# A change to a kernel

A Trainium2 kernel in Tile for eight cores. Each change is traced through the code before it is run; then its result is given, and at the end why.

## The reference

~~~python
import jax, jax.numpy as jnp
from jax import lax
import numpy as np
D_MODEL = 1024
BATCH = 1
SEQ = 2048
DEPTH = 1
D_MIX = D_MODEL
D_MLSTM = D_MIX // 2
D_CONV = D_MIX - D_MLSTM
N_MLSTM_HEADS = 4
HEAD_DIM = D_MLSTM // N_MLSTM_HEADS
N_CONV_GROUPS = 4
CONV_GROUP_DIM = D_CONV // N_CONV_GROUPS
CONV_WIDTH = 31
QK_CONV_WIDTH = 4
CHUNK = 128
D_FF = 4 * D_MODEL
EPS = 1e-6
D_IN_PROJ = 4 * D_MLSTM + 2 * N_MLSTM_HEADS + 2 * D_CONV
kernel_name = "hybrid_mlstm_conformerconv_sqrelu_sandwich"
def rms_norm(x, w):
    xf = x.astype(jnp.float32)
    y = xf * lax.rsqrt(jnp.mean(xf * xf, axis=-1, keepdims=True) + EPS)
    return (y * w.astype(jnp.float32)).astype(x.dtype)
def causal_depthwise_conv(x, w, b):
    width, ch = w.shape
    y = lax.conv_general_dilated(
        x, w[:, None, :].astype(x.dtype), window_strides=(1,), padding=((width - 1, 0),),
        dimension_numbers=("NWC", "WIO", "NWC"), feature_group_count=ch)
    return y + b.astype(x.dtype)
def mlstm_chunkwise(q, k, v, i_pre, f_pre):
    B, H, S, dh = q.shape
    nc = S // CHUNK
    def to_chunks(t):
        t = t.reshape((B, H, nc, CHUNK) + t.shape[3:])
        return jnp.moveaxis(t, 2, 0)
    q = q * (dh ** -0.5)
    log_f = jax.nn.log_sigmoid(f_pre)
    b_cum = jnp.cumsum(to_chunks(log_f), axis=-1)
    causal = jnp.tril(jnp.ones((CHUNK, CHUNK), dtype=bool))
    def step(carry, xs):
        C, n, m = carry
        qc, kc, vc, li, bc = xs
        inter = bc + m[..., None]
        D = bc[..., :, None] - bc[..., None, :] + li[..., None, :]
        D = jnp.where(causal, D, -jnp.inf)
        m_row = jnp.maximum(inter, jnp.max(D, axis=-1))
        w_inter = jnp.exp(inter - m_row)
        P = jnp.einsum("bhld,bhsd->bhls", qc, kc) * jnp.exp(D - m_row[..., None])
        num = w_inter[..., None] * jnp.einsum("bhld,bhde->bhle", qc, C) + jnp.einsum("bhls,bhse->bhle", P, vc)
        den = w_inter * jnp.einsum("bhld,bhd->bhl", qc, n) + jnp.sum(P, axis=-1)
        h = num / jnp.maximum(jnp.abs(den), jnp.exp(-m_row))[..., None]
        b_last = bc[..., -1]
        g = b_last[..., None] - bc + li
        m_new = jnp.maximum(b_last + m, jnp.max(g, axis=-1))
        decay = jnp.exp(b_last + m - m_new)
        wk = jnp.exp(g - m_new[..., None])[..., None] * kc
        C_new = decay[..., None, None] * C + jnp.einsum("bhsd,bhse->bhde", wk, vc)
        n_new = decay[..., None] * n + jnp.sum(wk, axis=-2)
        return (C_new, n_new, m_new), h
    init = (jnp.zeros((B, H, dh, dh), jnp.float32), jnp.zeros((B, H, dh), jnp.float32),
            jnp.zeros((B, H), jnp.float32))
    xs = (to_chunks(q), to_chunks(k), to_chunks(v), to_chunks(i_pre), b_cum)
    _, h = lax.scan(step, init, xs)
    return jnp.moveaxis(h, 0, 2).reshape(B, H, S, dh)
def setup_float32(seed: int = 0) -> dict:
    key = jax.random.key(0)
    ks = jax.random.split(key, 20)
    f32 = jnp.float32
    def gain(k, shape):
        return (1.0 + 0.1 * jax.random.normal(k, shape)).astype(f32)
    def dense(k, shape, fan_in):
        return (jax.random.normal(k, shape) * fan_in ** -0.5).astype(f32)
    f_bias = jnp.linspace(3.0, 6.0, N_MLSTM_HEADS)[None, :] + 0.1 * jax.random.normal(ks[4], (DEPTH, N_MLSTM_HEADS))
    i_bias = 0.1 * jax.random.normal(ks[5], (DEPTH, N_MLSTM_HEADS))
    return {
        "x": jax.random.normal(ks[0], (BATCH, SEQ, D_MODEL), f32),
        "pre_mix_norm_w": gain(ks[1], (DEPTH, D_MODEL)),
        "w_in": dense(ks[2], (DEPTH, D_MODEL, D_IN_PROJ), D_MODEL),
        "qk_conv_w": dense(ks[3], (DEPTH, QK_CONV_WIDTH, 2 * D_MLSTM), QK_CONV_WIDTH),
        "qk_conv_b": (0.02 * jax.random.normal(ks[6], (DEPTH, 2 * D_MLSTM))).astype(f32),
        "gate_bias": jnp.concatenate([i_bias, f_bias], axis=-1).astype(f32),
        "mlstm_norm_w": gain(ks[7], (DEPTH, D_MLSTM)),
        "conv_w": dense(ks[8], (DEPTH, CONV_WIDTH, D_CONV), CONV_WIDTH),
        "conv_b": (0.02 * jax.random.normal(ks[9], (DEPTH, D_CONV))).astype(f32),
        "conv_norm_w": gain(ks[10], (DEPTH, D_CONV)),
        "conv_norm_b": (0.02 * jax.random.normal(ks[11], (DEPTH, D_CONV))).astype(f32),
        "w_out": dense(ks[12], (DEPTH, D_MIX, D_MODEL), D_MIX),
        "post_mix_norm_w": gain(ks[13], (DEPTH, D_MODEL)),
        "pre_mlp_norm_w": gain(ks[14], (DEPTH, D_MODEL)),
        "w_ff1": dense(ks[15], (DEPTH, D_MODEL, D_FF), D_MODEL),
        "w_ff2": dense(ks[16], (DEPTH, D_FF, D_MODEL), D_FF),
        "post_mlp_norm_w": gain(ks[17], (DEPTH, D_MODEL)),
    }
def reference_float32(x, pre_mix_norm_w, w_in, qk_conv_w, qk_conv_b, gate_bias, mlstm_norm_w, conv_w, conv_b,
              conv_norm_w, conv_norm_b, w_out, post_mix_norm_w, pre_mlp_norm_w, w_ff1, w_ff2, post_mlp_norm_w):
    B, S, _ = x.shape
    H, dh = N_MLSTM_HEADS, HEAD_DIM
    for layer in range(DEPTH):
        h_in = rms_norm(x, pre_mix_norm_w[layer])
        proj = jnp.einsum("bsd,de->bse", h_in, w_in[layer])
        o1 = 2 * D_MLSTM
        o2 = o1 + D_MLSTM
        o3 = o2 + D_MLSTM
        o4 = o3 + 2 * H
        o5 = o4 + D_CONV
        qk_raw, v_raw, o_pre, gates, conv_val, conv_gate = (
            proj[..., :o1], proj[..., o1:o2], proj[..., o2:o3], proj[..., o3:o4], proj[..., o4:o5], proj[..., o5:])
        qk = jax.nn.silu(causal_depthwise_conv(qk_raw, qk_conv_w[layer], qk_conv_b[layer]))
        q, k = qk[..., :D_MLSTM], qk[..., D_MLSTM:]
        gates = gates.astype(jnp.float32) + gate_bias[layer].astype(jnp.float32)
        i_pre = jnp.transpose(gates[..., :H], (0, 2, 1))
        f_pre = jnp.transpose(gates[..., H:], (0, 2, 1))
        def heads(t):
            return jnp.transpose(t.reshape(B, S, H, dh), (0, 2, 1, 3)).astype(jnp.float32)
        h_tilde = mlstm_chunkwise(heads(q), heads(k), heads(v_raw), i_pre, f_pre)
        mu = jnp.mean(h_tilde, axis=-1, keepdims=True)
        var = jnp.mean(jnp.square(h_tilde - mu), axis=-1, keepdims=True)
        h_norm = (h_tilde - mu) * lax.rsqrt(var + EPS)
        h_norm = jnp.transpose(h_norm, (0, 2, 1, 3)).reshape(B, S, D_MLSTM)
        y_mlstm = (jax.nn.sigmoid(o_pre.astype(jnp.float32)) * h_norm
                   * mlstm_norm_w[layer].astype(jnp.float32)).astype(x.dtype)
        u = conv_val * jax.nn.sigmoid(conv_gate)
        u = causal_depthwise_conv(u, conv_w[layer], conv_b[layer])
        uf = u.astype(jnp.float32).reshape(B, S, N_CONV_GROUPS, CONV_GROUP_DIM)
        mu_c = jnp.mean(uf, axis=-1, keepdims=True)
        var_c = jnp.mean(jnp.square(uf - mu_c), axis=-1, keepdims=True)
        uf = ((uf - mu_c) * lax.rsqrt(var_c + EPS)).reshape(B, S, D_CONV)
        uf = uf * conv_norm_w[layer].astype(jnp.float32) + conv_norm_b[layer].astype(jnp.float32)
        y_conv = jax.nn.silu(uf).astype(x.dtype)
        y = jnp.einsum("bse,ed->bsd", jnp.concatenate([y_mlstm, y_conv], axis=-1), w_out[layer])
        x = x + rms_norm(y, post_mix_norm_w[layer])
        h2 = rms_norm(x, pre_mlp_norm_w[layer])
        a = jax.nn.relu(jnp.einsum("bsd,df->bsf", h2, w_ff1[layer]))
        m_out = jnp.einsum("bsf,fd->bsd", a * a, w_ff2[layer])
        x = x + rms_norm(m_out, post_mlp_norm_w[layer])
    return x
_drawn_inputs = setup_float32
def setup_float32(seed=0):
    import zlib
    import numpy as np
    out = dict(_drawn_inputs(seed))
    spreads = {}
    factors = {'qk_conv_b': 4.72, 'conv_norm_b': 4.86}
    for name, (base, spread) in spreads.items():
        noise = np.random.default_rng([zlib.crc32(name.encode()), seed]).standard_normal(out[name].shape)
        drawn = base * np.exp(spread * noise) if base else spread * noise
        out[name] = __import__('jax').numpy.asarray(drawn.astype(out[name].dtype))
    for name, factor in factors.items():
        out[name] = (out[name] * factor).astype(out[name].dtype)
    return out
def setup_inputs():
    return {k: jnp.asarray(v).astype(jnp.bfloat16) for k, v in setup_float32(0).items()}
def reference(**inputs):
    out = reference_float32(**{k: v.astype(jnp.float32) for k, v in inputs.items()})
    return jax.tree.map(lambda v: v.astype(jnp.bfloat16), out)
~~~

## The kernel

This version passes the check below. Parts that the changes do not touch are left out, as marked.

~~~python
import math
import numpy as np
import concourse.bass as bass
from concourse import mybir
from concourse.expressions import smax
from concourse.libnrt import PhysicalAddress
from concourse.replica_groups import get_dma_mask_from_physical, logical_to_physical_core_id
BF = mybir.dt.bfloat16
F32 = mybir.dt.float32
A = mybir.AluOpType
AF = mybir.ActivationFunctionType
ET = mybir.EngineType
EPS = 1e-6
GROUPS = [list(range(8))]
LNS = math.log(128.0 ** -0.5)
def input_shard_spec():
    return {}
def _bf16_table():
    t = np.zeros((128, 864), np.float32)
    t[:, 0:128] = np.eye(128)
    s = np.arange(128)
    t[:, 224:352] = np.where(s[:, None] > s[None, :], -1e30, 0.0)
    for h in range(4):
        for k in (h, 32 + h, 64 + h):
            t[k, 352 + 128 * h:352 + 128 * (h + 1)] = 1.0
    t[:, 128:192] = (s[:, None] % 64 == np.arange(64)[None, :])
    t[:, 192:224] = (s[:, None] % 32 == np.arange(32)[None, :])
    return t
def _rank_table():
    t = np.zeros((8, 128, 48), np.float32)
    for r in range(8):
        t[r, :, 0] = 1.0 if r > 0 else 0.0
        t[r, :, 8:16] = (np.arange(8) < r)[None, :]
        t[r, :, 16:24] = np.where(np.arange(8) < r, 0.0, -1e30)[None, :]
        for q in range(3):
            for h in range(4):
                t[r, 32 * q + h, 32 + 4 * q + h] = 1.0
        t[r, :, 24:28] = (np.arange(128)[:, None] == np.arange(4)[None, :])
    return t.reshape(8 * 128, 48)
def kernel(tc, ins, outs):
    nc = tc.nc
    out = outs[0]
    V, S, P, T = nc.vector, nc.scalar, nc.gpsimd, nc.tensor
# ... lines 44 to 57 left out
    ):
        sb = tc.alloc_tile_pool(name="act1", bufs=1)
        def mm(name, shape=(128, 512)):
            return pmm.tile(list(shape), F32, tag="mm", name=name)
        warm = cst.tile([128, 8], F32, name="warm")
        V.memset(warm[:], 0.0)
        S.activation(warm[:, 0:1], warm[:, 1:2], AF.Softplus)
        wz = wk.tile([128, 512], BF, tag="jk", bufs=2, name="wz")
        V.memset(wz[:], 0.0)
        cw = cst.tile([32, 512], BF, name="cw")
        V.memset(cw[:], 0.0)
        halfc = cst.tile([128, 8], F32, name="halfc")
        V.memset(halfc[:], -0.5)
        pid = nc.sync.partition_id()
        xt = [sb.tile([128, 1024], BF, name=f"x{j}") for j in range(2)]
        xh = sb.tile([32, 1024], BF, name="xh")
# ... lines 74 to 76 left out
        rt = cst.tile([128, 48], F32, name="rt")
        nc.sync.dma_start(out=rt[:], in_=rt_d[bass.ds(pid * 128, 128), :])
        bi = cst.tile([128, 224], BF, name="bi")
        P.dma_start(out=bi[:], in_=bt_d[:, 0:224])
        ident, eye2, eye32 = bi[:, 0:128], bi[:, 128:192], bi[:, 192:224]
        def vec(nm):
            src = ins[nm][0]
            return src.rearrange("t (k p) -> (t k) p", p=128) if nm == "qk_conv_w" else src.rearrange("(k p) -> k p", p=128)
        vra = cst.tile([48, 128], BF, name="vra")
        vrb = cst.tile([24, 128], BF, name="vrb")
        for nm, o, n in (("pre_mix_norm_w", 0, 8), ("qk_conv_b", 8, 8), ("qk_conv_w", 16, 32)):
            P.dma_start(out=vra[o:o + n, :], in_=vec(nm))
        P.dma_start(out=cw[0:31, :], in_=ins["conv_w"][0])
        wg = cst.tile([128, 8, 8], BF, name="wg")
        nc.sync.dma_start(out=wg[:], in_=w_in[:, :, 2048:2056])
        def wload(src):
            t = wts.tile([128, 8, 512] if src.shape[1] == 8 else [128, 4, 1024], BF, tag="w", name="w")
            nc.sync.dma_start(out=t[:], in_=src)
            return t
        w_k = wload(w_in[:, :, 512:1024])
        gb = cst.tile([4, 2], BF, name="gb")
        nc.sync.dma_start(out=gb[:], in_=ins["gate_bias"][0].rearrange("(g h) -> h g", g=2))
        bt = cst.tile([128, 640], BF, name="bt")
        nc.sync.dma_start(out=bt[:], in_=bt_d[:, 224:864])
        maskneg = bt[:, 0:128]
        def sel(h):
            return bt[:, 128 + 128 * h:256 + 128 * h]
# ... lines 104 to 106 left out
        w_q = wload(w_in[:, :, 0:512])
# ... lines 108 to 110 left out
        def pw_half(out_, in_, n=1):
            P.tensor_tensor(out_, in_, halfc[0:in_.shape[0], 0:n], A.pow)
        pwm = mm("pwm")
        for _ in range(10):
            T.matmul(pwm[:], wz[:, 0:128], wz[:], start=True, stop=True)
        hA = sb.tile([128, 5, 290], BF, name="hA")
        hB = sb.tile([128, 3, 290], BF, name="hB")
        def hT(k, a, b):
            return hA[:, k, a:b] if k < 5 else hB[:, k - 5, a:b]
        vt = cst.tile([128, 48], F32, name="vt")
        vt2 = cst.tile([128, 24], F32, name="vt2")
# ... lines 122 to 126 left out
        def pn_sq(i):
            t, p, _ = xs[i]
            ss = wk.tile([128, 2], F32, tag="ss", bufs=3, name="ss")
            jk = wk.tile([128, 512], BF, tag="jk", bufs=2, name="jk")
            jk2 = wk.tile([128, 512], BF, tag="jk2", bufs=1, name="jk2")
            S.activation(jk[0:p, :], t[:, 0:512], AF.Square, scale=1.0 / 32, accum_out=ss[0:p, 0:1])
            V.scalar_tensor_tensor(jk2[0:p, :], t[:, 512:1024], 1.0 / 1024, t[:, 512:1024], A.mult, A.mult, accum_out=ss[0:p, 1:2])
            ms = wk.tile([128, 2], F32, tag="ms", bufs=3, name="ms")
# ... lines 135 to 139 left out
        def pn_x(i):
            t, p, _ = xs[i]
            xq = wk.tile([128, 1024], BF, tag="xn", name="xq")
            V.tensor_scalar(xq[0:p, :], t[:], msq[i][0:p, 1:2], None, A.mult)
            xqs.append(xq)
        def pn_t(i):
            _, p, _ = xs[i]
            tp = ptp.tile([128, 5, 128], BF, tag="tp", name="tp")
            tq = pmm.tile([128, 3, 128], BF, tag="mm", name="tq")
            for k in range(8):
                dst = tp[:, k, 0:p] if k < 5 else tq[:, k - 5, 0:p]
                T.transpose(dst, xqs[i][0:p, 128 * k:128 * (k + 1)], bi[0:p, 0:p])
            tps.append((tp, tq))
        def pn_e(i):
            _, p, off = xs[i]
            for k in range(5, 8):
                S.activation(hB[:, k - 5, off:off + p], tps[i][1][:, k - 5, 0:p], AF.Copy, scale=pmw[:, k:k + 1])
            V.tensor_tensor(hA[:, :, off:off + p], tps[i][0][:, :, 0:p], pmw[:, 0:5].unsqueeze(2).to_broadcast([128, 5, p]), A.mult)
        pn_sq(0)
        pn_sq(1)
        pv = ptp.tile([128, 1024], BF, tag="tp", name="pv")
# ... lines 161 to 174 left out
        w2c = cst.tile([128, 16, 8], BF, name="w2c")
        S.activation(w2c[:], pw[:], AF.Copy, scale=0.5)
        WD = cst.tile([128, 16, 8, 32], BF, name="WD")
        def wd(g):
            P.tensor_tensor(WD[:, 4 * g:4 * g + 4].rearrange("p a b c -> p (a b) c"), eye32.unsqueeze(1).to_broadcast([128, 32, 32]),
                            w2c[:, 4 * g:4 * g + 4].rearrange("p a b -> p (a b)").unsqueeze(2).to_broadcast([128, 32, 32]), A.mult)
        I4 = rt[0:4, 24:28]
        S12 = rt[0:68, 32:44]
        gbf = cst.tile([4, 2], F32, name="gbf")
        gbn = cst.tile([4, 1], F32, name="gbn")
        zer = sb.tile([4, 256], F32, name="zer")
# ... lines 186 to 188 left out
        pay = sb.tile([128, 4, 130], BF, name="pay")
        P.memset(pay[:], 0.0)
        R = sb.tile([128, 256], BF, name="R")
        P.memset(R[:], 0.0)
        va = sb.tile([128, 2, 4, 130], BF, name="va")
        P.memset(va[:, :, :, 128:130], 1.0)
        u = sb.tile([128, 4, 290], BF, name="u")
        P.memset(u[:, :, 288:290], 0.0)
        US = sb.tile([128, 16, 266], BF, name="US")
        ones4 = cst.tile([4, 128], F32, name="ones4")
        P.memset(ones4[:], 1.0)
        lns = cst.tile([128, 1], F32, name="lns")
        P.memset(lns[:], LNS)
        def row(name, n=256):
            return sb.tile([4, n], F32, name=name)
# ... lines 204 to 211 left out
        stk = sb.tile([68, 256], F32, name="stk")
        P.memset(stk[:], 0.0)
        stk2 = sb.tile([68, 256], F32, name="stk2")
# ... lines 215 to 223 left out
        gpay = sb.tile([4, 2], F32, name="gpay")
        P.tensor_tensor(gpay[:, 0:1], mm_[:, 255:256], nb[:, 255:256], A.subtract)
        P.tensor_scalar(gpay[:, 1:2], nb[:, 255:256], -1.0, None, A.mult)
        gev = sb.tile([4, 8, 2], F32, name="gev")
        every = sb.tile([128, 8, 520], BF, name="every")
        r1, r2 = row("r1"), row("r2")
        hi, mi = sb.tile([4, 256], BF, name="hi"), sb.tile([4, 256], BF, name="mi")
# ... lines 231 to 237 left out
        def qk_mm(w, h, ch, eng):
            ps = mm("pqk")
            for k in range(8):
                T.matmul(ps[:, 0:259], w[:, k, 128 * h:128 * (h + 1)], hT(k, 29, 288), start=(k == 0), stop=(k == 7))
            z = wk.tile([128, 256], F32, tag="z", bufs=6, name="z")
            S.activation(z[:], ps[:, 0:256], AF.Identity, scale=qcw[:, ch:ch + 1], bias=qcb[:, ch:ch + 1])
            for j in range(1, 4):
                eng.scalar_tensor_tensor(z[:], ps[:, j:j + 256], qcw[:, 8 * j + ch:8 * j + ch + 1], z[:], A.mult, A.add)
            return z
        kT = sb.tile([128, 4, 256], BF, name="kT")
        qT = sb.tile([128, 4, 256], BF, name="qT")
        zk = [qk_mm(w_k, h, 4 + h, V) for h in range(4)]
        wd(0)
        for c in range(2):
            ps = mm("pv_")
            for k in range(8):
                T.matmul(ps[:], hT(k, 32 + 128 * c, 160 + 128 * c), w_v[:, k, :], start=(k == 0), stop=(k == 7))
            if c == 0:
                for h in range(2):
                    S.activation(kT[:, h, :], zk[h][:], AF.Silu)
            S.copy(va[:, c, :, 0:128], ps[:].rearrange("p (h e) -> p h e", h=4))
        for h in range(2, 4):
            S.activation(kT[:, h, :], zk[h][:], AF.Silu)
        pc = mm("pc")
        for c in range(2):
            T.matmul(pc[:, 8 * c:8 * c + 8], stk[0:36, 128 * c:128 * c + 128], S12[0:36, 0:8], start=True, stop=True)
        pv2 = ptp.tile([128, 1024], BF, tag="tp", name="pv2")
        T.transpose(pv2[:, 0:24], vrb[:], bi[0:24, 0:24])
        acol = sb.tile([128, 2, 8], F32, name="acol")
        V.tensor_copy(acol[:].rearrange("p a b -> p (a b)"), pc[:, 0:16])
        S.copy(vt2[:], pv2[:, 0:24])
        kw = sb.tile([128, 2, 4, 128], BF, name="kw")
        for c in range(2):
            tp = ptp.tile([128, 8, 128], BF, tag="tp", name="tpk")
            for h in range(4):
                T.transpose(tp[:, h, :], kT[:, h, 128 * c:128 * c + 128], ident)
            V.tensor_tensor(kw[:, c, :, :], tp[:, 0:4, :], acol[:, c, 4:8].unsqueeze(2).to_broadcast([128, 4, 128]), A.mult)
        zq = [qk_mm(w_q, h, h, V) for h in range(2)]
        for hp in range(2):
            ps = mm("pst")
            for h2 in range(2):
                h = 2 * hp + h2
                for c in range(2):
                    T.matmul(ps[:, 129 * h2:129 * h2 + 129], kw[:, c, h, :], va[:, c, h, 0:129], start=(c == 0), stop=(c == 1))
            S.copy(pay[:, 2 * hp:2 * hp + 2, 0:129], ps[:, 0:258].rearrange("p (h e) -> p h e", h=2))
        zq += [qk_mm(w_q, h, h, V) for h in range(2, 4)]
        for h in range(4):
            S.activation(qT[:, h, :], zq[h][:], AF.Silu)
        with tc.collective(replica_groups=GROUPS, shared_outs=[gev[:], every[:]], sems=2) as cc:
            i0 = cc.remote_dma_broadcast_einops(gev[:], gpay[:], remote_sem=cc.sems[0], repeat="R p f -> S p R f")
            i1 = cc.remote_dma_broadcast_einops(every[:], pay[:].rearrange("p h e -> p (h e)"), remote_sem=cc.sems[1], repeat="R p f -> S p R f")
            cc.wait_inc(cc.sems[0], i0, acquire=[gev[:]])
            wd(1)
            cc.wait_inc(cc.sems[1], i1, acquire=[every[:]])
        wd(2)
        wd(3)
        def vg(g):
            pga, pva = mm("pga"), mm("pva")
            for (ps, w) in ((pga, w_ga), (pva, w_va)):
                for k in range(8):
                    T.matmul(ps[:, 0:288], w[:, k, 128 * g:128 * (g + 1)], hT(k, 0, 288), start=(k == 0), stop=(k == 7))
            th = wk.tile([128, 288], BF, tag="th", name="th")
            S.activation(th[:], pga[:, 0:288], AF.Tanh, scale=0.5)
            V.scalar_tensor_tensor(u[:, g, 0:288], th[:], 1.0, pva[:, 0:288], A.add, A.mult)
        uD = nc.dram_tensor("u_shift", [2, 256, 290], BF)
        w_ou = [wload(w_out[:, :, 512 * i:512 * (i + 1)]) for i in range(2)]
        def shift(g):
            d = uD[g // 2]
            nc.sync.dma_start(out=d.rearrange("(g p) t -> p g t", p=128), in_=u[:, g:g + 2, :])
            for s in range(4):
                nc.sync.dma_start(out=US[32 * s:32 * s + 32, 4 * g:4 * g + 8, :], in_=d.rearrange("(k p) t -> p k t", p=32)[:, :, 8 * s:8 * s + 266])
        for g in range(2):
            vg(g)
        shift(0)
        pre, wl, suml, msk = (sb.tile([4, 8], F32, name=n) for n in ("pre", "wl", "suml", "msk"))
        Bv, Mv = gev[:, :, 1], gev[:, :, 0]
        z8 = cst.tile([4, 8], F32, name="z8")
        V.memset(z8[:], 0.0)
        V.tensor_tensor_scan(pre[:], Bv, z8[:], 0.0, A.add, A.add)
        V.tensor_tensor(msk[:], Bv, rt[0:4, 8:16], A.mult)
        pr = sb.tile([4, 2], F32, name="pr")
        V.tensor_reduce(pr[:, 0:1], msk[:], mybir.AxisListType.X, A.add)
        V.tensor_tensor(wl[:], Mv, pre[:], A.subtract)
        V.scalar_tensor_tensor(wl[:], wl[:], pr[:, 0:1], rt[0:4, 16:24], A.add, A.add)
        V.tensor_reduce(pr[:, 1:2], wl[:], mybir.AxisListType.X, A.max)
        V.tensor_tensor(pr[:, 1:2], pr[:, 1:2], pr[:, 0:1], A.max)
        wexp = sb.tile([4, 8], F32, name="wexp")
        V.tensor_scalar(suml[:], wl[:], pr[:, 1:2], None, A.subtract)
        mt = row("mt")
        al, be, em = stk2[0:4, :], stk2[32:36, :], stk2[64:68, :]
        t1, t2, t3 = r1, r2, sw
        V.tensor_scalar(mt[:], mm_[:], pr[:, 1:2], None, A.max)
        V.tensor_tensor(t1[:], mm_[:], mt[:], A.subtract)
        V.tensor_scalar(t3[:], mt[:], pr[:, 1:2], None, A.subtract)
        V.tensor_tensor(t2[:], nb[:], mt[:], A.subtract)
        V.tensor_scalar(t2[:], t2[:], 80.0, None, A.min)
        for g in range(2, 4):
            vg(g)
        shift(2)
        gate_t = cst.tile([1, 8], BF, name="gate_t")
        nc.sync.dma_start(out=gate_t[:], in_=every[0:1, 7, 0:8])
        xr = cst.tile([128, 4, 512], BF, name="xr")
        wpost = cst.tile([128, 512], BF, name="wpost")
        wpost2 = cst.tile([128, 512], BF, name="wpost2")
        for h in range(2):
            nc.sync.dma_start(out=xr[64 * h:64 * h + 64, :, :], in_=x[0, bass.ds(pid * 256, 256), 512 * h:512 * h + 512].rearrange("(t p) f -> p t f", p=64))
            nc.sync.dma_start(out=wpost[64 * h:64 * h + 64, :], in_=ins["post_mix_norm_w"][0:1, 512 * h:512 * h + 512].to_broadcast([64, 512]))
            nc.sync.dma_start(out=wpost2[64 * h:64 * h + 64, :], in_=ins["post_mlp_norm_w"][0:1, 512 * h:512 * h + 512].to_broadcast([64, 512]))
        w_1 = [wload(w1v[:, :, 512 * i:512 * (i + 1)]) for i in range(8)]
        w_2 = [wload(w2v[:, 4 * i:4 * i + 4, :]) for i in range(8)]
        S.activation(wexp[:], suml[:], AF.Exp)
        S.activation(al, t1[:], AF.Exp, bias=lns[0:4, :])
        S.activation(be, t3[:], AF.Exp, scale=-1.0, bias=lns[0:4, :])
        S.activation(em, t2[:], AF.Exp)
        wdg = sb.tile([4, 8, 4], F32, name="wdg")
        V.tensor_tensor(wdg[:], wexp[:].unsqueeze(2).to_broadcast([4, 8, 4]), I4.unsqueeze(1).to_broadcast([4, 8, 4]), A.mult)
        EE = []
        for h in range(4):
            pe = mm("pe")
            T.matmul(pe[:, 0:256], sel(h), R[:, 0:256], start=True, stop=False)
            T.matmul(pe[:, 0:128], ident, maskneg, start=False, stop=True)
            T.matmul(pe[:, 256:384], sel(h), R[:, 128:256], start=True, stop=False)
            T.matmul(pe[:, 256:384], ident, maskneg, start=False, stop=True)
            E = sb.tile([128, 384], BF, name=f"E{h}")
            S.activation(E[:, 0:256], pe[:, 0:256], AF.Exp, bias=acol[:, 0, h:h + 1])
            S.activation(E[:, 256:384], pe[:, 256:384], AF.Exp, bias=acol[:, 1, h:h + 1])
            EE.append(E)
        pc2 = mm("pc2")
        T.matmul(pc2[:, 24:56], ones4[:], wdg[:].rearrange("p a b -> p (a b)"), start=True, stop=True)
        for c in range(2):
            T.matmul(pc2[:, 12 * c:12 * c + 12], stk2[:, 128 * c:128 * c + 128], S12[:], start=True, stop=True)
        abe = sb.tile([128, 64], F32, name="abe")
        V.tensor_copy(abe[:, 0:56], pc2[:, 0:56])
        def abc(c, i, h=0, n=1):
            return abe[:, 12 * c + 4 * i + h:12 * c + 4 * i + h + n]
        EP = []
        for h in range(4):
            ps = mm("psc")
            T.matmul(ps[:, 0:256], kT[:, h, 0:128], qT[:, h, :], start=True, stop=True)
            T.matmul(ps[:, 256:384], kT[:, h, 128:256], qT[:, h, 128:256], start=True, stop=True)
            V.tensor_tensor(EE[h][:], ps[:, 0:384], EE[h][:], A.mult)
            EP.append(EE[h])
        for h in range(4):
            for r in range(7):
                o = i = every[:, r, 130 * h:130 * h + 130]
                wc = abe[:, 24 + 4 * r + h:25 + 4 * r + h]
                if h == 3 or (h == 1 and r % 2):
                    S.activation(o, i, AF.Copy, scale=wc)
                else:
                    V.tensor_scalar(o, i, wc, None, A.mult)
        tho = sb.tile([128, 2, 512], BF, name="tho")
        def ogate(c):
            ps = mm("po")
            for k in range(8):
                T.matmul(ps[:], hT(k, 32 + 128 * c, 160 + 128 * c), w_o[:, k, :], start=(k == 0), stop=(k == 7))
            S.activation(tho[:, c, :], ps[:], AF.Tanh, scale=0.5)
        cvb = sb.tile([128, 4, 256], BF, name="cvb")
        def dconv(g):
            ps = mm("pcv", (128, 256))
            for j in range(8):
                for b in range(4):
                    T.matmul(ps[32 * b:32 * b + 32, :], WD[:, 4 * g + b, j, :], US[:, 4 * g + b, 2 + j:258 + j], start=(j == 0), stop=(j == 7), tile_position=(0, 32 * b))
            S.activation(cvb[:, g, :], ps[:], AF.Identity, bias=cbv[:, g:g + 1])
        def cvtr(c, tp):
            for g in range(4):
                T.transpose(tp[:, 4 * c + g, :], cvb[:, g, 128 * c:128 * c + 128], ident)
        yT = cst.tile([128, 8, 256], BF, name="yT")
        def conv_stats(ps):
            st = wk.tile([128, 4, 6], F32, tag="cst_", name="st")
            mv = wk.tile([128, 4, 2], F32, tag="cmv_", name="mv")
            for g in range(4):
                V.bn_stats(st[:, g, :], ps[:, g, :])
            for g in range(4):
                V.bn_aggr(mv[:, g, :], st[:, g, :])
            rs = wk.tile([128, 12], F32, tag="rs", name="rs")
            V.tensor_scalar(rs[:, 0:4], mv[:, :, 1], EPS, None, A.add)
            pw_half(rs[:, 4:8], rs[:, 0:4], 4)
            return ps, mv, rs
        def conv_apply(ps, mv, rs):
            V.scalar_tensor_tensor(rs[:, 8:12], mv[:, :, 0], -1.0, rs[:, 4:8], A.mult, A.mult)
            zc = wk.tile([128, 512], BF, tag="zc", name="zc")
            for g in range(4):
                S.activation(zc[:, 128 * g:128 * g + 128], ps[:, g, :], AF.Identity, scale=rs[:, 4 + g:5 + g], bias=rs[:, 8 + g:9 + g])
            return zc
        def conv_out(c, zc):
            tp = ptp.tile([128, 8, 128], BF, tag="tp", name="tpc")
            for g in range(4):
                T.transpose(tp[:, g, :], zc[:, 128 * g:128 * g + 128], ident)
            for g in range(4):
                S.activation(yT[:, 4 + g, 128 * c:128 * c + 128], tp[:, g, :], AF.Silu, bias=cnb[:, g:g + 1], scale=cnw[:, g:g + 1])
        for g in range(2):
            dconv(g)
        Cin = sb.tile([128, 4, 130], BF, name="Cin")
        for hp in range(2):
            pci = mm("pci")
            for r in range(7):
                T.matmul(pci[:, 0:260], ident, every[:, r, 260 * hp:260 * hp + 260], start=(r == 0), stop=(r == 6))
            V.tensor_copy(Cin[:, 2 * hp:2 * hp + 2, :].rearrange("p b e -> p (b e)"), pci[:, 0:260])
        num = sb.tile([128, 2, 4, 130], F32, name="num")
        for h in range(4):
            pin, pit = mm("pin", (128, 2, 130)), mm("pit", (128, 2, 130))
            T.matmul(pit[:, 0, 0:129], EP[h][:, 0:128], va[:, 0, h, 0:129], start=True, stop=True)
            T.matmul(pit[:, 1, 0:129], EP[h][:, 128:256], va[:, 0, h, 0:129], start=True, stop=False)
            T.matmul(pit[:, 1, 0:129], EP[h][:, 256:384], va[:, 1, h, 0:129], start=False, stop=True)
            for c in range(2):
                T.matmul(pin[:, c, 0:129], qT[:, h, 128 * c:128 * c + 128], Cin[:, h, 0:129], start=True, stop=True)
            for c in range(2):
                tmp = wk.tile([128, 130], F32, tag="tmp", bufs=4, name="tmp")
                S.activation(tmp[:, 0:129], pin[:, c, 0:129], AF.Copy, scale=abc(c, 1, h))
                V.scalar_tensor_tensor(num[:, c, h, 0:129], pit[:, c, 0:129], abc(c, 0, h), tmp[:, 0:129], A.mult, A.add)
        for g in range(2, 4):
            dconv(g)
        ptv = ptp.tile([128, 8, 128], BF, tag="tp", name="ptv")
        cvtr(0, ptv)
        cvtr(1, ptv)
        ptv0, ptv1 = ptv[:, 0:4, :], ptv[:, 4:8, :]
        ogate(0)
        def head_stats(c):
            st = wk.tile([128, 4, 6], F32, tag="cst_", name="st2")
            mv = wk.tile([128, 4, 2], F32, tag="cmv_", name="mv2")
            for h in range(4):
                V.bn_stats(st[:, h, :], num[:, c, h, 0:128])
            dn = wk.tile([128, 4], F32, tag="dn", name="dn")
            V.scalar_tensor_tensor(dn[:], num[:, c, :, 128], -1.0, num[:, c, :, 128], A.mult, A.max)
            for h in range(4):
                V.bn_aggr(mv[:, h, :], st[:, h, :])
            V.tensor_tensor(dn[:], dn[:], abc(c, 2, 0, 4), A.max)
            V.reciprocal(dn[:], dn[:])
            v2 = wk.tile([128, 16], F32, tag="vr2", name="v2")
            V.tensor_tensor(v2[:, 0:4], dn[:], dn[:], A.mult)
            V.tensor_tensor(v2[:, 0:4], v2[:, 0:4], mv[:, :, 1], A.mult)
            V.tensor_scalar(v2[:, 0:4], v2[:, 0:4], EPS, None, A.add)
            pw_half(v2[:, 4:8], v2[:, 0:4], 4)
            return mv, dn, v2
        def head_apply(c, mv, dn, v2):
            V.tensor_tensor(v2[:, 8:12], v2[:, 4:8], dn[:], A.mult)
            V.scalar_tensor_tensor(v2[:, 12:16], mv[:, :, 0], -1.0, v2[:, 8:12], A.mult, A.mult)
            hn = wk.tile([128, 512], BF, tag="hn", name="hn")
            for h in range(4):
                if h % 2:
                    V.tensor_scalar(hn[:, 128 * h:128 * h + 128], num[:, c, h, 0:128], v2[:, 8 + h:9 + h], v2[:, 12 + h:13 + h], A.mult, A.add)
                else:
                    S.activation(hn[:, 128 * h:128 * h + 128], num[:, c, h, 0:128], AF.Identity, scale=v2[:, 8 + h:9 + h], bias=v2[:, 12 + h:13 + h])
            return hn
        def head_gate(c, hn):
            ym = wk.tile([128, 512], BF, tag="ym", bufs=1, name="ym")
            V.scalar_tensor_tensor(ym[:], tho[:, c, :], 1.0, hn[:], A.add, A.mult)
            return ym
        def head_out(c, ym):
            tp = ptp.tile([128, 8, 128], BF, tag="tp", name="tpy")
            for h in range(4):
                T.transpose(tp[:, h, :], ym[:, 128 * h:128 * h + 128], ident)
            V.scalar_tensor_tensor(yT[:, 0:4, 128 * c:128 * c + 128], tp[:, 0:4, :], 0.5, mlw.unsqueeze(2).to_broadcast([128, 4, 128]), A.mult, A.mult)
        x1 = [cst.tile([128, 512], BF, name=f"x1_{t}") for t in range(4)]
        h2T = cst.tile([128, 8, 256], BF, name="h2T")
        pairm = cst.tile([128, 2, 64], F32, name="pairm")
        P.tensor_copy(pairm[:], eye2.unsqueeze(1).to_broadcast([128, 2, 64]))
        ssx = cst.tile([128, 4], F32, name="ssx")
        def pair_sum(ss, n=1):
            pp = ptp.tile([128, 512], F32, tag="tp", name="pp")
            T.matmul(pp[:, 0:n], pairm[:].rearrange("p a b -> p (a b)"), ss, start=True, stop=True)
            return pp[:, 0:n]
        def wout_mm(t, ps, ks):
            for k in ks:
                for i in range(2):
                    T.matmul(ps[64 * i:64 * i + 64, :], yT[:, k, 64 * t:64 * t + 64], w_ou[i][:, k, :], start=(k == 0), stop=(k == 7), tile_position=(0, 64 * i))
        def post_a(ps):
            ss = wk.tile([128, 1], F32, tag="ssp", bufs=3, name="ssp")
            jk = wk.tile([128, 512], BF, tag="jk", bufs=2, name="jkp")
            S.activation(jk[:], ps[:], AF.Square, scale=1.0 / 32, accum_out=ss[:])
            return ss
        def wout_post(t, ps, ss):
            pp = pair_sum(ss[:])
            ms = wk.tile([128, 2], F32, tag="ms", bufs=3, name="msp")
            V.tensor_scalar(ms[:, 0:1], pp, EPS, None, A.add)
            pw_half(ms[:, 1:2], ms[:, 0:1])
            tt = wk.tile([128, 512], BF, tag="tt", name="tt")
            V.scalar_tensor_tensor(tt[:], ps[:], ms[:, 1:2], wpost[:], A.mult, A.mult)
            V.tensor_tensor(x1[t][:], tt[:], xr[:, t, :], A.add)
            jk = wk.tile([128, 512], BF, tag="jk", bufs=2, name="jkx")
            S.activation(jk[:], x1[t][:], AF.Square, scale=1.0 / 32, accum_out=ssx[:, t:t + 1])
        def wout_tr(t):
            tp = ptp.tile([128, 4, 2, 64], BF, tag="tp", name="tp2")
            for k in range(4):
                T.transpose(tp[:, k].rearrange("p a b -> p (a b)"), x1[t][:, 128 * k:128 * (k + 1)], ident)
            V.tensor_tensor(h2T[:, :, 64 * t:64 * t + 64].rearrange("p (h k) t -> p h k t", h=2), tp[:].rearrange("p k h t -> p h k t"),
                            pmlp.rearrange("p (h k) -> p h k", h=2).unsqueeze(3).to_broadcast([128, 2, 4, 64]), A.mult)
        hs0 = head_stats(0)
        hs1 = head_stats(1)
        hn0 = head_apply(0, *hs0)
        ym0 = head_gate(0, hn0)
        cs0 = conv_stats(ptv0)
        head_out(0, ym0)
        ogate(1)
        hn1 = head_apply(1, *hs1)
        ym1 = head_gate(1, hn1)
        zc0 = conv_apply(*cs0)
        po = [mm("pwo") for _ in range(4)]
        so = [None] * 4
        order = (0, 1, 2, 3, 4, 5, 6, 7)
        cs1 = conv_stats(ptv1)
        wout_mm(0, po[0], order[:4])
        head_out(1, ym1)
        wout_mm(1, po[1], order[:4])
        conv_out(0, zc0)
        zc1 = conv_apply(*cs1)
        wout_mm(2, po[2], order[:4])
        wout_mm(3, po[3], order[:4])
        wout_mm(0, po[0], order[4:])
        so[0] = post_a(po[0])
        conv_out(1, zc1)
        wout_mm(1, po[1], order[4:])
        so[1] = post_a(po[1])
        wout_post(0, po[0], so[0])
        wout_mm(2, po[2], order[4:])
        so[2] = post_a(po[2])
        wout_post(1, po[1], so[1])
        wout_mm(3, po[3], order[4:])
        so[3] = post_a(po[3])
        wout_tr(0)
        wout_post(2, po[2], so[2])
        wout_tr(1)
        sb.release()
        sb = tc.alloc_tile_pool(name="act2", bufs=1, reuse_waits="tile")
        a2T = sb.tile([128, 32, 256], BF, name="a2T")
        def ff1(f, c0, n):
            ps = mm("pf")
            for k in range(8):
                T.matmul(ps[:, 0:n], w_1[f // 4][:, k, 128 * (f % 4):128 * (f % 4) + 128], h2T[:, k, c0:c0 + n], start=(k == 0), stop=(k == 7))
            rl = wk.tile([128, 256], BF, tag="rl", bufs=3, name="rl")
            S.activation(rl[:, 0:n], ps[:, 0:n], AF.Relu)
            V.tensor_tensor(a2T[:, f, c0:c0 + n], rl[:, 0:n], rl[:, 0:n], A.mult)
        for f in range(8):
            ff1(f, 0, 128)
            if f == 0:
                wout_post(3, po[3], so[3])
            if f == 3:
                wout_tr(2)
# ... lines 576 to 579 left out
        r2 = cst.tile([128, 4], F32, name="r2sq")
        r4 = cst.tile([128, 4], F32, name="r4")
# ... lines 582 to 588 left out
        land = sb.tile([128, 4, 8, 512], BF, name="land")
        fins = [sb.tile([128, 512], BF, name=f"fin{t}") for t in range(4)]
        def ff2_mm(t, ps, fs):
            for f in fs:
                for i in range(2):
                    T.matmul(ps[64 * i:64 * i + 64, :], a2T[:, f, 64 * t:64 * t + 64], w_2[f // 4][:, f % 4, 512 * i:512 * i + 512], start=(f == 0), stop=(f == 31), tile_position=(0, 64 * i))
        def ff2_post(t, ps, ss):
            pp = pair_sum(ss[:])
            q = wk.tile([128, 8], F32, tag="nq", name="nq")
# ... lines 598 to 606 left out
            tt = wk.tile([128, 512], BF, tag="tt", name="tt2")
# ... lines 608 to 619 left out
        with tc.collective(replica_groups=GROUPS, shared_outs=[land[:]], sems=4) as cc:
            for arm in tc.SwitchCoreId([ET.Pool], n=128):
# ... lines 622 to 629 left out
                else:
                    cc.wait_entry_barrier(synchronizes=[land[:]])
                    tot = 0
                    for rr in range(1, 8):
                        p2 = logical_to_physical_core_id(base + rr, arm.node_id_4, trn_type="TRN2")
                        tot += bin(get_dma_mask_from_physical(p2, pd)).count("1")
                    for t in range(4):
                        for h in range(2):
                            P.dma_start(out=ov[h, t, :, 0, :], in_=fins[t][64 * h:64 * h + 64, :])
                        cc.wait_inc(cc.sems[t], tot, acquire=[land[:, t]])
                        for h in range(2):
                            P.dma_start(out=ov[h, t, :, 1:8, :], in_=land[64 * h:64 * h + 64, t, 1:8, :])
        sb.release()
def _np_bf16(a):
    import ml_dtypes
    return a.astype(ml_dtypes.bfloat16)
~~~

## The check

Each version is built for the chip and then run in the instruction-level simulator with its race detector on. The run must end, and the outputs must be finite and agree with the reference within bounds. A version can fail by a data race, a semaphore race, a deadlock, NaN or inf, wrong values, a read of memory that it has not written, or a refusal by the build. The simulator fills memory that was never written with NaN and refuses most reads of bytes that still belong to an earlier tile. Tile gives a tile its slot at its first write; tiles of one tag take their slots in the order in which the code first writes them, while other ready work may be reordered; a deadlock over slots is found when the kernel is built.

## Change 1, to the kernel above

~~~diff
--- before.py
+++ after.py
@@ -266,31 +266,6 @@
         acol = sb.tile([128, 2, 8], F32, name="acol")
         V.tensor_copy(acol[:].rearrange("p a b -> p (a b)"), pc[:, 0:16])
         S.copy(vt2[:], pv2[:, 0:24])
-        kw = sb.tile([128, 2, 4, 128], BF, name="kw")
-        for c in range(2):
-            tp = ptp.tile([128, 8, 128], BF, tag="tp", name="tpk")
-            for h in range(4):
-                T.transpose(tp[:, h, :], kT[:, h, 128 * c:128 * c + 128], ident)
-            V.tensor_tensor(kw[:, c, :, :], tp[:, 0:4, :], acol[:, c, 4:8].unsqueeze(2).to_broadcast([128, 4, 128]), A.mult)
-        zq = [qk_mm(w_q, h, h, V) for h in range(2)]
-        for hp in range(2):
-            ps = mm("pst")
-            for h2 in range(2):
-                h = 2 * hp + h2
-                for c in range(2):
-                    T.matmul(ps[:, 129 * h2:129 * h2 + 129], kw[:, c, h, :], va[:, c, h, 0:129], start=(c == 0), stop=(c == 1))
-            S.copy(pay[:, 2 * hp:2 * hp + 2, 0:129], ps[:, 0:258].rearrange("p (h e) -> p h e", h=2))
-        zq += [qk_mm(w_q, h, h, V) for h in range(2, 4)]
-        for h in range(4):
-            S.activation(qT[:, h, :], zq[h][:], AF.Silu)
-        with tc.collective(replica_groups=GROUPS, shared_outs=[gev[:], every[:]], sems=2) as cc:
-            i0 = cc.remote_dma_broadcast_einops(gev[:], gpay[:], remote_sem=cc.sems[0], repeat="R p f -> S p R f")
-            i1 = cc.remote_dma_broadcast_einops(every[:], pay[:].rearrange("p h e -> p (h e)"), remote_sem=cc.sems[1], repeat="R p f -> S p R f")
-            cc.wait_inc(cc.sems[0], i0, acquire=[gev[:]])
-            wd(1)
-            cc.wait_inc(cc.sems[1], i1, acquire=[every[:]])
-        wd(2)
-        wd(3)
         def vg(g):
             pga, pva = mm("pga"), mm("pva")
             for (ps, w) in ((pga, w_ga), (pva, w_va)):
@@ -306,9 +281,33 @@
             nc.sync.dma_start(out=d.rearrange("(g p) t -> p g t", p=128), in_=u[:, g:g + 2, :])
             for s in range(4):
                 nc.sync.dma_start(out=US[32 * s:32 * s + 32, 4 * g:4 * g + 8, :], in_=d.rearrange("(k p) t -> p k t", p=32)[:, :, 8 * s:8 * s + 266])
-        for g in range(2):
+        vg(0)
+        kw = sb.tile([128, 2, 4, 128], BF, name="kw")
+        for c in range(2):
+            tp = ptp.tile([128, 8, 128], BF, tag="tp", name="tpk")
+            for h in range(4):
+                T.transpose(tp[:, h, :], kT[:, h, 128 * c:128 * c + 128], ident)
+            V.tensor_tensor(kw[:, c, :, :], tp[:, 0:4, :], acol[:, c, 4:8].unsqueeze(2).to_broadcast([128, 4, 128]), A.mult)
+        vg(1)
+        shift(0)
+        for hp in range(2):
+            ps = mm("pst")
+            for h2 in range(2):
+                h = 2 * hp + h2
+                for c in range(2):
+                    T.matmul(ps[:, 129 * h2:129 * h2 + 129], kw[:, c, h, :], va[:, c, h, 0:129], start=(c == 0), stop=(c == 1))
+            S.copy(pay[:, 2 * hp:2 * hp + 2, 0:129], ps[:, 0:258].rearrange("p (h e) -> p h e", h=2))
+        with tc.collective(replica_groups=GROUPS, shared_outs=[gev[:], every[:]], sems=2) as cc:
+            i0 = cc.remote_dma_broadcast_einops(gev[:], gpay[:], remote_sem=cc.sems[0], repeat="R p f -> S p R f")
+            i1 = cc.remote_dma_broadcast_einops(every[:], pay[:].rearrange("p h e -> p (h e)"), remote_sem=cc.sems[1], repeat="R p f -> S p R f")
+            cc.wait_inc(cc.sems[0], i0, acquire=[gev[:]])
+            wd(1)
+            cc.wait_inc(cc.sems[1], i1, acquire=[every[:]])
+        wd(2)
+        wd(3)
+        for g in range(2, 4):
             vg(g)
-        shift(0)
+        shift(2)
         pre, wl, suml, msk = (sb.tile([4, 8], F32, name=n) for n in ("pre", "wl", "suml", "msk"))
         Bv, Mv = gev[:, :, 1], gev[:, :, 0]
         z8 = cst.tile([4, 8], F32, name="z8")
@@ -331,9 +330,9 @@
         V.tensor_scalar(t3[:], mt[:], pr[:, 1:2], None, A.subtract)
         V.tensor_tensor(t2[:], nb[:], mt[:], A.subtract)
         V.tensor_scalar(t2[:], t2[:], 80.0, None, A.min)
-        for g in range(2, 4):
-            vg(g)
-        shift(2)
+        zq = [qk_mm(w_q, h, h, V) for h in range(4)]
+        for h in range(4):
+            S.activation(qT[:, h, :], zq[h][:], AF.Silu)
         gate_t = cst.tile([1, 8], BF, name="gate_t")
         nc.sync.dma_start(out=gate_t[:], in_=every[0:1, 7, 0:8])
         xr = cst.tile([128, 4, 512], BF, name="xr")
@@ -370,6 +369,13 @@
         V.tensor_copy(abe[:, 0:56], pc2[:, 0:56])
         def abc(c, i, h=0, n=1):
             return abe[:, 12 * c + 4 * i + h:12 * c + 4 * i + h + n]
+            for r in range(7):
+                o = i = every[:, r, 130 * h:130 * h + 130]
+                wc = abe[:, 24 + 4 * r + h:25 + 4 * r + h]
+                if h == 3 or (h == 1 and r % 2):
+                    S.activation(o, i, AF.Copy, scale=wc)
+                else:
+                    V.tensor_scalar(o, i, wc, None, A.mult)
         EP = []
         for h in range(4):
             ps = mm("psc")
@@ -377,14 +383,6 @@
             T.matmul(ps[:, 256:384], kT[:, h, 128:256], qT[:, h, 128:256], start=True, stop=True)
             V.tensor_tensor(EE[h][:], ps[:, 0:384], EE[h][:], A.mult)
             EP.append(EE[h])
-        for h in range(4):
-            for r in range(7):
-                o = i = every[:, r, 130 * h:130 * h + 130]
-                wc = abe[:, 24 + 4 * r + h:25 + 4 * r + h]
-                if h == 3 or (h == 1 and r % 2):
-                    S.activation(o, i, AF.Copy, scale=wc)
-                else:
-                    V.tensor_scalar(o, i, wc, None, A.mult)
         tho = sb.tile([128, 2, 512], BF, name="tho")
         def ogate(c):
             ps = mm("po")
@@ -425,8 +423,6 @@
                 T.transpose(tp[:, g, :], zc[:, 128 * g:128 * g + 128], ident)
             for g in range(4):
                 S.activation(yT[:, 4 + g, 128 * c:128 * c + 128], tp[:, g, :], AF.Silu, bias=cnb[:, g:g + 1], scale=cnw[:, g:g + 1])
-        for g in range(2):
-            dconv(g)
         Cin = sb.tile([128, 4, 130], BF, name="Cin")
         for hp in range(2):
             pci = mm("pci")
@@ -445,13 +441,8 @@
                 tmp = wk.tile([128, 130], F32, tag="tmp", bufs=4, name="tmp")
                 S.activation(tmp[:, 0:129], pin[:, c, 0:129], AF.Copy, scale=abc(c, 1, h))
                 V.scalar_tensor_tensor(num[:, c, h, 0:129], pit[:, c, 0:129], abc(c, 0, h), tmp[:, 0:129], A.mult, A.add)
-        for g in range(2, 4):
+        for g in range(4):
             dconv(g)
-        ptv = ptp.tile([128, 8, 128], BF, tag="tp", name="ptv")
-        cvtr(0, ptv)
-        cvtr(1, ptv)
-        ptv0, ptv1 = ptv[:, 0:4, :], ptv[:, 4:8, :]
-        ogate(0)
         def head_stats(c):
             st = wk.tile([128, 4, 6], F32, tag="cst_", name="st2")
             mv = wk.tile([128, 4, 2], F32, tag="cmv_", name="mv2")
@@ -524,35 +515,42 @@
                             pmlp.rearrange("p (h k) -> p h k", h=2).unsqueeze(3).to_broadcast([128, 2, 4, 64]), A.mult)
         hs0 = head_stats(0)
         hs1 = head_stats(1)
+        for g in range(4):
+            dconv(g)
+        ogate(0)
+        ptv = ptp.tile([128, 8, 128], BF, tag="tp", name="ptv")
+        cvtr(0, ptv)
+        cvtr(1, ptv)
+        ptv0, ptv1 = ptv[:, 0:4, :], ptv[:, 4:8, :]
         hn0 = head_apply(0, *hs0)
+        hn1 = head_apply(1, *hs1)
+        cs0 = conv_stats(ptv0)
         ym0 = head_gate(0, hn0)
-        cs0 = conv_stats(ptv0)
+        zc0 = conv_apply(*cs0)
+        ogate(1)
+        cs1 = conv_stats(ptv1)
         head_out(0, ym0)
-        ogate(1)
-        hn1 = head_apply(1, *hs1)
+        po = [mm("pwo") for _ in range(2)]
+        so = [None] * 4
+        wout_mm(0, po[0], range(4))
+        conv_out(0, zc0)
+        wout_mm(1, po[1], range(4))
         ym1 = head_gate(1, hn1)
-        zc0 = conv_apply(*cs0)
-        po = [mm("pwo") for _ in range(4)]
-        so = [None] * 4
-        order = (0, 1, 2, 3, 4, 5, 6, 7)
-        cs1 = conv_stats(ptv1)
-        wout_mm(0, po[0], order[:4])
+        zc1 = conv_apply(*cs1)
         head_out(1, ym1)
-        wout_mm(1, po[1], order[:4])
-        conv_out(0, zc0)
-        zc1 = conv_apply(*cs1)
-        wout_mm(2, po[2], order[:4])
-        wout_mm(3, po[3], order[:4])
-        wout_mm(0, po[0], order[4:])
+        wout_mm(0, po[0], range(4, 8))
         so[0] = post_a(po[0])
+        wout_mm(1, po[1], range(4, 8))
+        so[1] = post_a(po[1])
         conv_out(1, zc1)
-        wout_mm(1, po[1], order[4:])
-        so[1] = post_a(po[1])
+        po += [mm("pwo") for _ in range(2)]
+        wout_mm(2, po[2], range(4))
         wout_post(0, po[0], so[0])
-        wout_mm(2, po[2], order[4:])
+        wout_mm(3, po[3], range(4))
+        wout_post(1, po[1], so[1])
+        wout_mm(2, po[2], range(4, 8))
         so[2] = post_a(po[2])
-        wout_post(1, po[1], so[1])
-        wout_mm(3, po[3], order[4:])
+        wout_mm(3, po[3], range(4, 8))
         so[3] = post_a(po[3])
         wout_tr(0)
         wout_post(2, po[2], so[2])
~~~

### Trace

1. The diff, in order.
- Hunk 1 takes `kw`, `zq`, `pst`, `pay` copies, `qT` and the first collective from before `def vg`.
- Hunk 2 puts back `vg(0)`, `kw`, `vg(1)`, `shift(0)`, `pst`, the collective, `wd(2)`, `wd(3)`, `vg(2)`, `vg(3)`, `shift(2)`. It touches `u`, `uD`, `US`, `pay`, `gev`, `every`, the tags `mm`, `tp`, `th`, and the two semaphores.
- Hunk 3 puts the four `zq` and the `qT` Silus after the `V` chain on `gev`; tag `z`.
- Hunk 4 adds a loop over `r` beneath the return in `abc`; names `every`, `abe`.
- Hunk 5 removes the loop over `h` and `r` that scaled `every`.
- Hunk 6 removes `dconv(0)`, `dconv(1)` ahead of `Cin`.
- Hunk 7 makes the later loop `range(4)` and removes `ptv` and `ogate(0)` there.
- Hunk 8 adds another `dconv` loop over four groups, then `ogate(0)` and `ptv`; it reorders head and conv steps and allocates `po` two and two; tags `cst_`, `cmv_`, `hn`, `zc`, `ym`, `tp`, `mm`.

2. Hunk 1 and 2: does anything moved earlier read unwritten bytes? `vg(0)` reads `hT`, `w_ga`, `w_va`, and `u` receives columns 0:288 from it, with 288:290 from `P.memset(u[:, :, 288:290], 0.0)`. All those producers still precede it; the loads of `w_ga` and `w_va` are in left-out lines, which precede the old position and the new one alike. `shift(0)` reads `u[:, 0:2, :]` after `vg(0)` and `vg(1)`, and `shift(2)` reads `u[:, 2:4, :]` after `vg(2)` and `vg(3)`. No unwritten read.

3. Is the collective still fed? `i1` reads `pay`, written for hp=0 (heads 0, 1) and hp=1 (heads 2, 3) by `S.copy(pay[:, 2 * hp:2 * hp + 2, 0:129], ...)`; column 129 comes from the memset. `kw` for c=0 and c=1 is complete before `pst`. `gev` is acquired by semaphore 0 and `every` by semaphore 1, before the first readers `V.tensor_tensor_scan(pre[:], Bv, ...)` and the `gate_t` DMA. The waits moved along with the block, and each semaphore keeps one broadcast. Closed.

4. Could the weight ring `w` now stall? `w_ou` is loaded before the matmuls of `zq`, where formerly it followed them. The ring's depth is left out. If a `w_ou` load had to wait for `w_q`, the sync queue would hold `shift(0)` behind it. The `zq` matmuls need only `w_q`, `hT` and `mm` slots, and their `V` and `S` readers need `gev` at most; `gev` comes from Pool-issued remote writes of `gpay`. None of that waits on `US` or the sync queue. `US` is first needed by `dconv`, later in PE order. No cycle follows.

5. Hunk 3: `zk` takes four of the six `z` slots and `zq` the next four, so `zq[2]` reuses slot 0 after the Silu of `zk[0]` into `kT`. That Silu is far earlier. `qT` is first read in `psc` and `pin`, both after its Silus. Closed by `S.activation(qT[:, h, :], zq[h][:], AF.Silu)`.

6. Hunks 4 and 5: who scales `every` now? The helper reads
`return abe[:, 12 * c + 4 * i + h:12 * c + 4 * i + h + n]`
and the new `for r in range(7):` sits at the same indentation below it. It belongs to `abc`'s body, after an unconditional return. It is never executed: `abc(0, 1, 0)` returns the slice 4:5 and emits no instruction. The names cause no Python error, since `i` and `h` are parameters and `o`, `wc` are locals that are never used.

The outer `for h in range(4)` version is deleted. So `every[:, r, 130*h:130*h+130]` keeps the raw broadcast payload for r=0, r=3 and r=6 alike. Columns 24:56 of `abe`, the weights from `wexp`, are computed and read by no one.

7. What reads the raw data? `T.matmul(pci[:, 0:260], ident, every[:, r, 260 * hp:260 * hp + 260], start=(r == 0), stop=(r == 6))` sums seven ranks, for hp=0 heads 0 and 1, for hp=1 heads 2 and 3. Formerly each term carried the weight exp(`wl` minus the maximum). `wl` includes `rt[0:4, 16:24]`, which holds 0 for q < rank and -1e30 otherwise, so ranks not before this core had weight 0.

On rank 0, all eight entries of `wl` are about -1e30, `pr[:, 1:2]` becomes the maximum with `pr[:, 0:1]` = 0, and the seven weights are 0: `Cin` must be 0. Now it is the sum of ranks 0 to 6, the core's own and six future chunks. On rank 3, ranks 3 to 6 are added wrongly and ranks 0 to 2 lose their decay. On rank 7, all seven belong, but the relative decays are 1.

8. Does the error reach the result? `tmp` is `pin` times `abc(c, 1, h)`, which is `be`, exp of `pr1 - mt` plus `LNS`. On rank 0 that is exp(-mt)·128^-0.5, with mt starting near the first tokens' maximum, so it is of the same order as `al` for those rows. The head with the slowest forgetting keeps such weight over much of the 256 tokens. Both numerator and column 128, the denominator, are wrong, and a sum over foreign values cannot cancel under `head_stats` normalisation. Half of `yT` carries it into `w_out`.

9. Could it turn non-finite first? `every` is finite bf16; `mt` is at least `pr1`, so `be` is at most 128^-0.5. `dn` is the maximum of |den| and `em`, where `em` is an exponential and so positive. The variance gets `EPS` before `pow`. No overflow arises, so the values stay finite.

10. Hunks 6 to 8: `dconv` runs for g=0..3 twice. Each pass rewrites `cvb[:, g, :]` from unchanged `WD`, `US` and `cbv`, with `start=(j == 0)` opening the sums again, so the second pass gives identical bytes. `cvtr` follows the second pass. Wasteful but harmless.

11. Slots in the tail: does `hn1` before `ym0` lock the `hn` tag? The default depth of `wk` is left out, but `cmv_` uses that default, and `hs1` was written while `hs0`'s `mv` still awaited `head_apply(0)`; so it is at least two, and `hn0`, `hn1` fit. `cs0`'s `mv` takes `hs0`'s slot after `hn0`; `cs1`'s follows `hn1`. `ym` has one slot: `ym0` is released by `head_out(0)` before `ym1`. `zc0` is consumed by `conv_out(0)` before `zc1`. `ptv` stays in `tp` until `zc1`, beside one transient tile, as needed before. `po` now holds fewer `mm` tiles live together.

12. Ranking: no earlier race, refusal or deadlock was found. The unreachable scaling loop is certain on every schedule, and leaves unmasked, undecayed states in `Cin`. The forecast is a finite but wrong output.

Verdict before the run: it gives wrong values (chance of passing: 3 in 100).

### Result

The version gave wrong values.

~~~text
AssertionError: relative error 2.633539e-01 > 2e-2
assert 0.2633539141653177 < 0.02
~~~

## Trying a fix

Step 6 found the fault: the scaling of `every` sits unreachable under the return in `abc`. The relative error 2.633539e-01 against the bound 2e-2 is the finite wrong output of steps 7 to 9. The loop needs its `for h in range(4):` back, outside `abc`, before `pci` reads `every`.

~~~diff
--- before.py
+++ after.py
@@ -370,4 +370,5 @@
         def abc(c, i, h=0, n=1):
             return abe[:, 12 * c + 4 * i + h:12 * c + 4 * i + h + n]
+        for h in range(4):
             for r in range(7):
                 o = i = every[:, r, 130 * h:130 * h + 130]
~~~

The header at kernel level ends `abc` and makes the 28 scalings run once each, after `abe` is written and before `pci`. Ranks not before this core get weight 0 again, and the others their decay. No tile or slot is added; the `gate_t` read of `every` comes earlier and takes index 7, which the scalings of `range(7)` do not write. The failing run ended, so its slots sufficed. A second value fault hidden by the first is the remaining, small risk. Chance of passing: 93 in 100.

The patched version passed the check.

The pass confirms that the missing scaling was the only fault that this check met; the patched version was not run on a chip. The patch cures it, adds no order beyond what the restored scalings need, and gives up nothing of the change: the loop stays ahead of `EP`, where the diff had put it. The first `for g in range(4):` loop over `dconv(g)` is still redundant.

## Why change 1 failed

By Python's rule, statements after an unconditional return never run, and an instruction enters the program only when the line that emits it runs. Before the change the loop stood at kernel level after `EP`, under its own `for h in range(4):`, and so wrote `every` before `pci` read it. A chip would be harmed too, since the scaling is absent from the program itself; that is settled by the code.

The trace in hindsight. Step 6 decided it, and steps 7 to 9 carry it rightly to a finite error. The pass after one added loop header bears them out.

Step 4 argued without the left-out depth of the `w` ring, and its "Pool-issued remote writes" has no printed line for the issuing engine; step 2 rested on left-out loads of `w_ga` and `w_va`, step 8 on the left-out lines that compute `mm_`, from which it judged the size of `be`, and step 11 on the left-out depth of `wk`. The failing run reached the comparison of values and the patched version passed, which settles for the simulator that no deadlock over these slots and no refusal stood in the way. The size of the error was not forecast, and how it splits over the cores was not shown by a run.

To carry over. When a diff moves a loop that emits instructions to a place just below a small helper, check by indentation whether it still runs at kernel level or has become dead code after the helper's return, and then who still writes the buffer it scaled.
